# A change to a kernel

A Trainium2 kernel in raw Bass. Each change is traced through the code before it is run; then its result is given, and at the end why.

## The inputs

From the reference program:

~~~python
D_MODEL = 1024
BATCH = 1
SEQ = 256
DEPTH = 2
DEC_BATCH = 8
DEC_SEQ = 4
PAST_LEN = 256
PAGE_SIZE = 128
POOL_WIDTH = D_MODEL // 4
POOL_WINDOWS = (2, 4, 8, 16)
POOL_GROUPS = len(POOL_WINDOWS)
POOL_GROUP_WIDTH = POOL_WIDTH // POOL_GROUPS
POOL_BUF = max(POOL_WINDOWS) - 1
CONV_WIDTH = D_MODEL // 4
CONV_K = 31
CONV_BUF = CONV_K - 1
ATT_HEADS = 4
ATT_HEAD_DIM = D_MODEL // 8
ATT_WIDTH = ATT_HEADS * ATT_HEAD_DIM
ROT_DIM = ATT_HEAD_DIM // 4
ROPE_THETA = 500000.0
MOBA_BLOCK = 256
MOBA_TOPK = 3
MOBA_QUERY_ROWS = 128
MIX_WIDTH = POOL_WIDTH + CONV_WIDTH + ATT_WIDTH
IN_WIDTH = POOL_WIDTH + 2 * CONV_WIDTH + 3 * ATT_WIDTH
N_MEM = 256
MEM_HEADS = 4
MEM_HEAD_DIM = D_MODEL // MEM_HEADS
D_FF = ((8 * D_MODEL // 3 + 127) // 128) * 128
EPS = 1e-6
kernel_name = 'hybrid_pool_conv_moba_decoder_step'
~~~

The reference program's inputs, by name, type and shape:

~~~text
x_prompt: float32 [1, 256, 1024]
x_sample: float32 [8, 4, 1024]
cache_att_k: float32 [2, 20, 128, 4, 128]
cache_att_v: float32 [2, 20, 128, 4, 128]
cache_mem_k: float32 [2, 8, 256, 4, 256]
cache_mem_v: float32 [2, 8, 256, 4, 256]
state_pool: float32 [2, 8, 15, 256]
state_conv: float32 [2, 8, 30, 256]
page_table: int32 [8, 2]
mem_prompt: float32 [1, 256, 1024]
ln_ffn1: float32 [2, 1024]
w_ffn1_in: float32 [2, 1024, 5632]
w_ffn1_out: float32 [2, 2816, 1024]
ln_mix: float32 [2, 1024]
w_in: float32 [2, 1024, 2304]
pool_w: float32 [2, 4, 64, 64]
pool_scale: float32 [2, 256]
conv_dw_w: float32 [2, 31, 256]
conv_dw_b: float32 [2, 256]
conv_ln_g: float32 [2, 256]
conv_ln_b: float32 [2, 256]
conv_pw_w: float32 [2, 256, 256]
conv_pw_b: float32 [2, 256]
att_q_norm: float32 [2, 128]
att_k_norm: float32 [2, 128]
w_out: float32 [2, 1024, 1024]
ln_cross: float32 [2, 1024]
ln_mem: float32 [2, 1024]
w_cq: float32 [2, 1024, 1024]
w_ckv: float32 [2, 1024, 2048]
cq_norm: float32 [2, 256]
ck_norm: float32 [2, 256]
w_co: float32 [2, 1024, 1024]
ln_ffn2: float32 [2, 1024]
w_ffn2_in: float32 [2, 1024, 5632]
w_ffn2_out: float32 [2, 2816, 1024]
~~~

## The kernel

This version passes the check below. Parts that the changes do not touch are left out, as marked.

~~~python
from contextlib import ExitStack
import numpy as np
import concourse.bass as bass
from concourse import mybir
F32 = mybir.dt.float32
F32R = mybir.dt.float32r
I32 = mybir.dt.int32
ACT = mybir.ActivationFunctionType
ALU = mybir.AluOpType
AX = mybir.AxisListType
P = 128
D_MODEL, SEQ, DEPTH, SAMPLES, NEW, PAST, PAGE = 1024, 256, 2, 8, 4, 256, 128
TS = SAMPLES * NEW
T = SEQ + TS
KD = D_MODEL // P
D_FF = ((8 * D_MODEL // 3 + 127) // 128) * 128
KF = D_FF // P
POOL_W, CONV_W, HEADS, DH = 256, 256, 4, 128
ATT_W = HEADS * DH
WINDOWS = (2, 4, 8, 16)
PBUF, CONV_K = max(WINDOWS) - 1, 31
CBUF = CONV_K - 1
# ... lines 23 to 27 left out
PX = PBUF + SEQ + SAMPLES * (PBUF + NEW)
CX = CBUF + SEQ + SAMPLES * (CBUF + NEW)
# ... lines 30 to 32 left out
for _name, _n in (("ident", P), ("causal", P), ("own", TS), ("pick", 2 * KD - 1), ("inv_win", 2), ("inv_first", 2 * max(WINDOWS)), ("cos", T), ("sin", T), ("swap", ROPE_DIM)):
    COLS[_name] = (_at, _at + _n)
    _at += _n
N_CONST = _at
PROWS = {}
_at = 0
for _name, _n in (("ln_ffn1", 8), ("ln_mix", 8), ("ln_cross", 8), ("ln_mem", 8), ("ln_ffn2", 8), ("pool_scale", 2),
                  ("conv_dw_b", 2), ("conv_ln_g", 2), ("conv_ln_b", 2), ("conv_pw_b", 2), ("att_q_norm", 1),
                  ("att_k_norm", 1), ("cq_norm", 2), ("conv_dw_w", 2 * CONV_K)):
    PROWS[_name] = (_at, _n)
    _at += _n
N_PROWS = _at
PARAMS_BY_POOL = ("conv_dw_w", "conv_dw_b", "conv_ln_g", "conv_ln_b", "conv_pw_b")
PARAMS_BY_ACT = tuple(_n for _n in PROWS if _n not in PARAMS_BY_POOL)
CX_ORDER = []
# ... lines 48 to 57 stand in the diff
                        *((_n, 0, 1) for _n in MIX_ORDER), ("wout", 4, 4),
                        ("cq", 4, 4), ("ckv", 8, 0), *((_n, 0, 1) for _n in CX_ORDER), ("co", 4, 4), ("f2in", KF, KF),
                        ("f2out", 12, 4)):
    if _nu:
        UNITS[_name] = _u
    TURNS.setdefault(_name, []).extend(range(_t, _t + _nt))
    _u += _nu
    _t += _nt
N_UNITS = _u
RING_UNITS = N_UNITS + N_UNITS % 2
N_TURNS = _t
assert N_TURNS % 2 == 0
ROPE_ORDER = (0, 2, 1, 3)
FIRST = 0
UNIT = 2048
OUT_PARTS = (8, 8, KF - 16)
def shape_constants():
# ... lines 75 to 80 left out
    cb, ct = np.arange(TS) // NEW, np.arange(TS) % NEW
# ... lines 82 to 87 left out
    for g, win in enumerate(WINDOWS):
        rows = slice(64 * (g % 2), 64 * (g % 2) + 64)
        inv[rows, g // 2] = 1.0 / win
        first[rows, g // 2, :] = 1.0 / np.minimum(np.arange(max(WINDOWS)) + 1, win)
# ... lines 92 to 95 left out
    pos = np.concatenate([np.arange(SEQ), PAST + np.arange(TS) % NEW]).astype(np.float32)
# ... lines 97 to 101 left out
def trunk_kernel(nc, a, o):
    with ExitStack() as ctx:
# ... lines 104 to 124 left out
        diag = sb("diag", [2, SAMPLES * HEADS, TS])
# ... lines 126 to 136 left out
        sprobs = at("att_sample_probs", [PAST + TS], F32, hl0 + 6144)
        new_probs_t = at("att_new_probs_t", [ROWS], F32, hl0 + 6144 + 4 * (PAST + TS))
# ... lines 139 to 146 left out
        qk_squares = at("qk_squares", [KD, T], F32, y_at)
# ... lines 148 to 153 left out
        norm_r = sb("norm_r", [T])
# ... lines 155 to 158 left out
        conv_a = at("conv_a", [2, T], F32, kv_at + 8192)
        conv_gate = at("conv_gate", [2, T], F32, kv_at + 8192 + 8 * T)
# ... lines 161 to 170 left out
        tap_products = at("tap_products", [TS, CONV_K], F32, kt_at + 8192)
# ... lines 172 to 185 left out
        v_t = az("v_t", [HEADS, T])
        k_tok = az("k_tok", [3, ATT_W])
        v_tok = az("v_tok", [3, ATT_W])
        pxt = az("pool_ext", [2, PX])
        cxt = az("conv_ext", [2, CX])
        pool_d = az("pool_diff", [2, PX])
        fresh = az("fresh", [4, TS])
# ... lines 193 to 204 left out
        M = ctx.enter_context(nc.psum_tensor("fixed", [P, 4, 512], F32))
        SCORES, STAT, OUTS, NEWS = 0, 1, 2, 3
# ... lines 207 to 210 left out
        acc_ready, acc_free = sem("acc_ready"), sem("acc_free")
# ... lines 212 to 219 left out
        gate_ready, zsq_ready, rq_ready, z_normed, z_done = (
            sem(n) for n in ("gate_ready", "zsq_ready", "rq_ready", "z_normed", "z_done"))
        mixer_idle, mixer_params, states_in = sem("mixer_idle"), sem("mixer_params"), sem("states_in")
        tiles_free, out_landed, carry_landed = sem("tiles_free"), sem("out_landed"), sem("carry_landed")
        pooled, fresh_ready = sem("pooled"), sem("fresh_ready")
# ... lines 225 to 228 left out
        kt_whole, act_passed, dve_passed = sem("kt_whole"), sem("act_passed"), sem("dve_passed")
        prm_ready, gate_in = sem("prm_ready"), sem("gate_in")
        r_ready, pool_in, y_rounded = sem("r_ready"), sem("pool_in"), sem("y_rounded")
# ... lines 232 to 242 left out
        sp_passed, pool_passed, pe_passed = sem("sp_passed"), sem("pool_passed"), sem("pe_passed")
        x_sample_rows = mem_kt[0:TS, 1, 0:4, :].rearrange("p k c -> p (k c)")
# ... lines 245 to 250 left out
        def ap(t, offset, dims, parts=P, part0=0):
            full = t[part0:part0 + parts]
            return bass.AP(tensor=full.tensor, offset=full.offset + offset, ap=[[full.ap[0][0], parts], *dims])
# ... lines 254 to 258 left out
        def conv_new(c):
            return cxt[:, c, CBUF + SEQ:].rearrange("p (b r) -> p b r", b=SAMPLES)
# ... lines 261 to 264 left out
        def diagonal(c):
            return ap(diag, c * SAMPLES * HEADS * TS, [[HEADS * TS + NEW, SAMPLES], [TS, HEADS], [1, NEW]])
        def spread_q(dve, att):
            for d in range(1 if att else 2):
                src = ap(z, (0 if att else d * T) + SEQ, [[NEW, SAMPLES], [T if att else 2 * T, HEADS], [1, NEW]])
                last = dve.tensor_copy(diagonal(d), src)
            last.then_inc(q_diag_ready, 1)
# ... lines 272 to 275 left out
        def head_rows(h):
            return slice(TS * h, TS * h + TS)
        def normalise_probs(dve, L, exp_sem, exp_value, tile, parts, done):
# ... lines 279 to 281 left out
            for h in range(HEADS):
                for c, s in enumerate(parts):
                    dve.tensor_scalar(tile[:, h, s], tile[:, h, s], sm(48 + 2 * h + c), None, ALU.mult).then_inc(done, 1)
# ... lines 285 to 293 left out
        def passed(L, i, t):
            return turn_value(L, i, t) + 2
        def release(u):
# ... lines 297 to 306 left out
            name = [n for n in UNITS if UNITS[n] <= prev and (n.startswith("f") or n in ("win", "wout", "cq", "ckv", "co"))][-1]
# ... lines 308 to 343 left out
        def _(sp):
# ... lines 345 to 349 left out
            def load(L, i, u, src, nk=8, gates=False):
                sp.wait_ge(lo_ready, half_value(L, i, u, 1))
                sp.sem_inc(sp_passed, 1)
# ... lines 353 to 373 left out
            with sp.Fori(0, DEPTH) as L:
                ffn_in(L, "f1in", a["w_ffn1_in"])
                ffn_out(L, "f1out", a["w_ffn1_out"])
                square(L, "win", a["w_in"], WIN_COLUMNS)
# ... lines 378 to 385 left out
            sp.dma_start(o["y_sample"].rearrange("b t d -> (b t) d"), y_rows[0:TS, 2, :]).then_inc(final_landed, 16)
            sp.wait_ge(final_landed, 32)
        @block.gpsimd
        def _(pool):
# ... lines 390 to 394 left out
            pool.dma_start(o["s_pool"][:, :, 0:PBUF - NEW, :], a["state_pool"][:, :, NEW:PBUF, :]).then_inc(carry_landed, 16)
            pool.dma_start(o["s_conv"][:, :, 0:CBUF - NEW, :], a["state_conv"][:, :, NEW:CBUF, :]).then_inc(carry_landed, 16)
# ... lines 397 to 399 left out
            def pooling(c):
                def add(out, a, b):
                    return pool.tensor_tensor(out, a, b, ALU.add)
                e = pxt[:, c, :]
# ... lines 404 to 406 left out
                w, w0 = slice(PBUF, PX), slice(PBUF, PBUF + max(WINDOWS))
# ... lines 408 to 420 left out
                for g, s in zip(sums, (low, high)):
                    pool.tensor_scalar(pool_diff(c)[s, w], g[s, w], inv[s, :], None, ALU.mult)
                pool.drain()
                for g, s in zip(sums, (low, high)):
                    pool.tensor_tensor(pool_diff(c)[s, w0], g[s, w0], first[s, :], ALU.mult)
# ... lines 426 to 429 left out
            with pool.Fori(0, DEPTH) as L:
                pool.wait_ge(mixer_idle, L + 1)
                for g in range(4):
                    s = slice(64 * (g % 2), 64 * (g % 2) + 64)
                    pool.dma_start(pool_w[s, g // 2, s], a["pool_w"][L, g]).then_inc(mixer_params, 16)
                pool.dma_start(pw_w[:, :, :], a["conv_pw_w"][L].rearrange("(k p) c -> p k c", p=P)).then_inc(mixer_params, 16)
                pool.dma_start(ck_gain[:, :], a["ck_norm"][L].partition_broadcast(P)).then_inc(mixer_params, 16)
                pool.dma_start(pool_rows[0:120, :], a["state_pool"][L].rearrange("b r c -> (b r) c")).then_inc(states_in, 16)
                pool.dma_start(conv_rows[0:120, :, :], a["state_conv"][L].rearrange("(n b) r c -> (b r) n c", n=2)).then_inc(states_in, 16)
                for n in range(2):
                    load_pages(pool, L, n, page_numbers(pool, n))
                pool.wait_ge(pool_in, L + 1)
                pool.sem_inc(pool_passed, 1)
                for c in range(2):
                    pooling(c)
                pool.sem_inc(pooled, 1)
                for c in range(2):
                    windows = ap(cxt, c * CX + CBUF + SEQ, [[CBUF + NEW, SAMPLES], [1, NEW], [1, CONV_K]])
                    taps = ap(prm, PROWS["conv_dw_w"][0] + c, [[0, SAMPLES], [0, NEW], [2, CONV_K]])
                    products = ap(tap_products, 0, [[NEW * CONV_K, SAMPLES], [CONV_K, NEW], [1, CONV_K]])
                    pool.tensor_tensor(products, windows, taps, ALU.mult)
                    pool.drain()
                    left = CONV_K
                    while left > 1:
                        half = (left + 1) // 2
                        first = ap(tap_products, 0, [[CONV_K, TS], [1, left - half]])
                        pool.tensor_tensor(first, first, ap(tap_products, half, [[CONV_K, TS], [1, left - half]]), ALU.add)
                        pool.drain()
                        left = half
                    pool.tensor_scalar(conv_acc[:, c, SEQ:T], ap(tap_products, 0, [[CONV_K, TS]]), par("conv_dw_b", c), None, ALU.add)
                    pool.drain()
                pool.sem_inc(conv_new_done, 1)
                for b in (2, 3, 6, 7):
# ... lines 463 to 467 left out
                    pool.sem_inc(pool_passed, 1)
                    load_pages(pool, L, SAMPLES + b, numbers)
                pool.wait_ge(acc_free, passed(L, 0, TURNS["state_out"][0]))
                for name, tile in (("att_k", k_tok), ("att_v", v_tok)):
                    pool.dma_start(o["p_" + name][L].rearrange("o (c p) h d -> p (o c) (h d)", p=P), tile[:, 0:2, :]).then_inc(out_landed, 16)
                    pool.dma_start(o["s_" + name][L].rearrange("b t h d -> (b t) (h d)"), tile[0:TS, 2, :]).then_inc(out_landed, 16)
                pool.dma_start(o["s_pool"][L][:, PBUF - NEW:PBUF, :], sstate[0:TS, 0:POOL_W]).then_inc(out_landed, 16)
                pool.dma_start(o["s_conv"][L][:, CBUF - NEW:CBUF, :], sstate[0:TS, POOL_W:]).then_inc(out_landed, 16)
                pool.dma_start(o["p_pool"][L, 0], pstate[0:PBUF, 0, :]).then_inc(out_landed, 16)
                pool.dma_start(o["p_conv"][L, 0], pstate[0:CBUF, 1, :]).then_inc(out_landed, 16)
                pool.wait_ge(out_landed, L * 160 + 128)
                pool.sem_inc(tiles_free, 1)
                pool.wait_ge(conv_silu, L + 1)
                for n in range(2 * SAMPLES):
# ... lines 482 to 484 left out
                    elif b < 2:
                        pool.wait_ge(acc_ready, passed(L, 0, TURNS["mem_k"][2 * (n - 2) + 1]))
# ... lines 487 to 490 left out
                    pool.sem_inc(pool_passed, 1)
# ... lines 492 to 495 left out
                pool.wait_ge(acc_free, passed(L, 0, TURNS["ckv"][7]))
# ... lines 497 to 499 left out
                pool.sem_inc(tiles_free, 1)
            pool.wait_ge(carry_landed, 32)
        @block.scalar
        def _(act):
            def copy(out, in_):
                return act.activation(out, in_, ACT.Copy)
            def split(L, i, u, base=0):
# ... lines 507 to 509 left out
                if kind == "turn":
                    act.wait_ge(acc_ready, passed(L, i, n_before))
# ... lines 512 to 517 left out
            def norm_in(L, n, m):
                if n == 0:
                    act.wait_ge(acc_free, passed(L, 0, -1))
                else:
                    act.wait_ge(acc_free, passed(L, 0, TURNS[("", "f1out", "wout", "co")[n]][m]))
                for k in (2 * m, 2 * m + 1):
                    act.activation(h_hi[:, k, :], x[:, k, :], ACT.Copy, scale=par(NORMS[n], k)).then_inc(x_rounded, 1)
                act.activation(x_squares[:, 2 * m:2 * m + 2, :], x[:, 2 * m:2 * m + 2, :], ACT.Square).then_inc(sq_ready, 1)
            def norm_root(L, n):
                act.wait_ge(stat_ready, L * 4 + n + 1)
                act.activation(norm_r[:, :], M[:, STAT, 0:T], ACT.Sqrt, bias=eps, scale=1.0 / D_MODEL).then_inc(root_ready, 1)
# ... lines 529 to 551 left out
            for c in range(2):
                act.activation(norm_tmp[:, 4 * c:4 * c + 4, 0:256], rows_in[:, 0, c, :], ACT.Square, accum_out=sm(1 + c))
# ... lines 554 to 557 left out
            with act.Fori(0, DEPTH) as L:
# ... lines 559 to 563 left out
                def key_half(L, t, n, out):
                    act.wait_ge(acc_ready, passed(L, 0, t))
                    copy(out, G[:, t % 2, 0, :]).then_inc(kt_half, 1)
                def att_keys(b):
                    t = TURNS["att_k"][b]
                    numbers = page_numbers(act, b + 2)
                    if b >= 2:
                        act.wait_ge(score_done, L * 16 + b - 1)
                        act.sem_inc(act_passed, 1)
                    act.wait_ge(acc_ready, passed(L, 0, t))
                    act.sem_inc(act_passed, 1)
                    copy(att_kt[:, b % 2, :, :].rearrange("p h c -> p (h c)"), G[:, t % 2, :, :].rearrange("p e c -> p (e c)")).then_inc(kt_whole, 1)
                    load_pages(act, L, b + 2, numbers)
                    act.drain()
                    act.wait_ge(acc_free, passed(L, 0, t - 1))
                    act.sem_inc(acc_free, 1)
                def prompt_exp(h):
                    act.wait_ge(p_bias, L * 2 + 1)
                    for c, s in ((0, slice(0, 128)), (1, slice(128, 384))):
                        act.activation(probs[:, h, s], probs[:, h, s], ACT.Exp, bias=sm(16 + 2 * h + c), scale=DH ** -0.5,
                                       accum_out=sm(24 + 2 * h + c)).then_inc(p_exp, 1)
                for n in range(9):
# ... lines 586 to 598 stand in the diff
                    if n == 7:
                        for b in range(4):
                            att_keys(b)
                            if b == 2:
                                prompt_exp(0)
                                prompt_exp(1)
                    if n == 8:
                        prompt_exp(2)
                        prompt_exp(3)
                        for b in range(4, SAMPLES):
                            att_keys(b)
                act.wait_ge(s_bias, L * 2 + 1)
                act.activation(sprobs[:, :], sprobs[:, :], ACT.Exp, bias=sm(5), scale=DH ** -0.5, accum_out=sm(6)).then_inc(s_exp, 1)
                act.wait_ge(ln_centred, L + 1)
                act.activation(conv_sq[:, :, :], conv_acc[:, :, :], ACT.Square).then_inc(ln_sq, 1)
                t = TURNS["pool"][0]
                act.wait_ge(acc_ready, passed(L, 0, t))
# ... lines 616 to 618 left out
                act.activation(norm_r[:, :], M[:, STAT, 0:T], ACT.Sqrt, bias=eps, scale=1.0 / CONV_W).then_inc(ln_root, 1)
                for b in (4, 5):
                    numbers = page_numbers(act, b)
                    act.wait_ge(v_used, L * (2 * SAMPLES) + b - 4 + 1)
                    act.sem_inc(act_passed, 1)
                    load_pages(act, L, SAMPLES + b, numbers)
                act.wait_ge(ln_out, L + 1)
                for c in range(2):
                    last = act.activation(conv_act[:, c, :], conv_acc[:, c, :], ACT.Silu, bias=par("conv_ln_b", c))
                last.then_inc(conv_silu, 1)
                t = TURNS["pw"][0]
                act.wait_ge(acc_ready, passed(L, 0, t))
# ... lines 631 to 643 left out
                act.wait_ge(acc_ready, passed(L, 0, TURNS["cq"][3]))
                for j in range(4):
                    act.wait_ge(acc_free, passed(L, 0, TURNS["cq"][j]))
                    act.activation(squares[:, 2 * j:2 * j + 2, :], z[:, 2 * j:2 * j + 2, :], ACT.Square).then_inc(zsq_ready, 1)
                for n in range(4):
                    t = TURNS["ckv"][n]
                    split(L, 0, UNITS["ckv"] + n + 1)
                    for c in range(2):
                        act.wait_ge(acc_ready, passed(L, 0, t))
                        act.activation(G[:, t % 2, c, 256:512], G[:, t % 2, c, 0:MDH], ACT.Square,
                                       accum_out=sm(32 + 4 * c + n)).then_inc(mk_sq, 1)
                    if n == 0:
                        t = TURNS["cq_stat"][0]
                        act.wait_ge(acc_ready, passed(L, 0, t))
# ... lines 658 to 679 left out
                for j in range(2):
# ... lines 681 to 684 left out
                    act.wait_ge(acc_ready, passed(L, 0, t))
                    copy(y_hi[:, 4 * j:4 * j + 4, 0:SEQ].rearrange("p (e k) t -> p e k t", e=2),
# ... lines 687 to 694 left out
        def _(dve):
            def tt(out, in0, in1, op):
                return dve.tensor_tensor(out, in0, in1, op)
            def stt(out, in0, scalar, in1, op0, op1):
                return dve.scalar_tensor_tensor(out, in0, scalar, in1, op0, op1)
            def split(L, i, u):
                n = chunks_of(u) * 128
                for half in range(2):
                    s = slice(half * n, half * n + n)
                    dve.wait_ge(hi_ready, half_value(L, i, u, half))
                    tt(w_lo[:, u % 2, s], raw[:, u % 2, s], w_hi[:, u % 2, s].bitcast(F32), ALU.subtract
                       ).then_inc(lo_ready, half_inc(u, half))
            def hi_lo(items, done, first_step=None):
                n = len(items)
                for k in range(n + 2):
# ... lines 710 to 714 left out
                    if k >= 2:
                        _, src, hi, lo = items[k - 2]
                        done(tt(lo, src, hi.bitcast(F32), ALU.subtract), k - 2)
# ... lines 718 to 720 left out
            def norm_in(L, n, m):
                for k in (2 * m, 2 * m + 1):
                    dve.wait_ge(x_rounded, L * 32 + 8 * n + k + 1)
                    stt(h_lo[:, k, :], x[:, k, :], par(NORMS[n], k), h_hi[:, k, :].bitcast(F32), ALU.mult, ALU.subtract).then_inc(h_ready, 1)
                if m > 0:
                    dve.wait_ge(sq_ready, L * 16 + 4 * n + m + 1)
                    ins = tt(x_squares[:, 0:2, :], x_squares[:, 0:2, :], x_squares[:, 2 * m:2 * m + 2, :], ALU.add)
# ... lines 728 to 731 left out
            def norm_root(L, n):
                dve.wait_ge(root_ready, L * 4 + n + 1)
                dve.reciprocal(norm_r[:, :], norm_r[:, :])
                dve.drain()
            def scaled(out, in_):
                return tt(out, in_, ap(norm_r, 0, [[0, 2], [1, T]]), ALU.mult)
            def free(ins):
                return ins.then_inc(acc_free, 1)
            def acc(L, t, i=0):
                dve.wait_ge(acc_ready, passed(L, i, t))
                return G[:, t % 2, :, :]
            def residual(L, t, m, scale):
                pair = acc(L, t)
                free(stt(x[:, 2 * m:2 * m + 2, :], pair[:, :, 0:T], scale, x[:, 2 * m:2 * m + 2, :], ALU.mult, ALU.add))
            def ffn(L, which, fin, fout):
                u0, t0 = UNITS[fin], TURNS[fin][0]
                def pair_in(i):
                    for j in range(2):
# ... lines 750 to 754 left out
                        scaled(gate_up[:, :, :], pair[:, :, 0:T]).then_inc(gate_scaled, 1)
                        free(dve.drain())
                        dve.wait_ge(silu_ready, L * (2 * KF) + i * 2 + (which * KF + j + 1))
                        tt(gate_up[:, 1, :], gate_up[:, 0, :], gate_up[:, 1, :], ALU.mult)
# ... lines 759 to 763 left out
                        tt(lo, gate_up[:, 1, :], hi.bitcast(F32), ALU.subtract).then_inc(g_ready, 1)
# ... lines 765 to 776 left out
            dve.sem_inc(acc_free, 2)
            dve.sem_inc(lo_ready, 4)
            dve.sem_inc(mixer_idle, 1)
            for n in range(10):
                if n == 6:
# ... lines 782 to 784 left out
                    for c in range(2):
                        dve.tensor_scalar(rows_in[:, 0, c, :], rows_in[:, 0, c, :], sm(3 + c), None, ALU.mult).then_inc(mem_norm, 1)
                dve.wait_ge(start_turned, n + 1)
                bank = M[:, n % 4, :]
                if n == 4:
                    ins = dve.tensor_copy(x[:, :, SEQ:T], bank[:, 0:KD * TS].rearrange("p (k t) -> p k t", k=KD))
                elif n == 5:
                    ins = dve.tensor_copy(prm_all[:, :, :], bank[:, 0:2 * N_PROWS].rearrange("p (l r) -> p l r", l=2))
                else:
                    k = 2 * (n % 6)
                    dst = mem_t[:, k:k + 2, :] if n >= 6 else x[:, k:k + 2, 0:SEQ]
# ... lines 796 to 798 left out
            with dve.Fori(0, DEPTH) as L:
# ... lines 800 to 805 left out
                dve.memset(pxt[:, :, 0:PBUF], 0.0)
                dve.memset(cxt[:, :, 0:CBUF], 0.0)
                def pool_new(c):
                    return pxt[:, c, PBUF + SEQ:].rearrange("p (b r) -> p b r", b=SAMPLES)
                pair = acc(L, TURNS["state_in"][0])
                for c in range(2):
                    for half in range(2):
                        dve.tensor_copy(conv_new(c)[:, 4 * half:4 * half + 4, 0:CBUF],
                                        pair[:, 0, 240 * c + 120 * half:240 * c + 120 * half + 120].rearrange("p (b r) -> p b r", b=4))
                    last = dve.tensor_copy(pool_new(c)[:, :, 0:PBUF], pair[:, 1, 120 * c:120 * c + 120].rearrange("p (b r) -> p b r", b=SAMPLES))
                free(last)
                def taps(j0, j1):
                    for j in range(j0, j1):
                        w = PROWS["conv_dw_w"][0] + 2 * j
                        for c in range(2):
                            out, src = conv_acc[:, c, 0:SEQ], cxt[:, c, j:j + SEQ]
                            if j == 0:
                                dve.tensor_scalar(out, src, prm[:, w + c:w + c + 1], par("conv_dw_b", c), ALU.mult, ALU.add)
                            else:
                                stt(out, src, prm[:, w + c:w + c + 1], out, ALU.mult, ALU.add)
                        dve.drain()
                def win(n, j0=0, j1=0):
                    split(L, 0, UNITS["win"] + n + 1)
                    if n == 0:
                        norm_root(L, 1)
                    dve.drain()
                    taps(j0, j1)
# ... lines 833 to 877 stand in the diff
                    sin2 = ap(const, COLS["sin"][0], [[0, 2], [1, T]], ROPE_DIM)
                    free(tt(rope_tmp[0:ROPE_DIM, :, :], pair[0:ROPE_DIM, :, 0:T], sin2, ALU.mult))
                    tt(turned, turned, cos2, ALU.mult)
                    dve.drain()
# ... lines 882 to 891 stand in the diff
                    out = ap(probs, 2 * j * 384, [[384, 2], [256, 2], [1, P]])
                    tt(out, blocks, causal4, ALU.add)
                    free(dve.tensor_copy(probs[:, 2 * j:2 * j + 2, P:2 * P], pair[:, :, P:2 * P]))
                dve.drain()
                peak = small[:, 72:80].rearrange("p (h c) -> p h c", c=2)
                dve.tensor_reduce(peak[:, :, 0], probs[:, :, 0:P], AX.X, ALU.max, negate=True)
# ... lines 898 to 912 stand in the diff
                dve.tensor_copy(sprobs[:, 0:PAST], M[:, SCORES, 0:PAST])
                tt(sprobs[:, PAST:], M[:, NEWS, 0:TS], cc("own"), ALU.add)
                dve.drain()
                dve.tensor_reduce(sm(64), sprobs[:, :], AX.X, ALU.max, negate=True)
                dve.drain()
                dve.tensor_scalar(sm(5), sm(64), DH ** -0.5, None, ALU.mult).then_inc(s_bias, 1)
                dve.wait_ge(acc_free, passed(L, 0, TURNS["att_k"][SAMPLES - 1]))
                dve.sem_inc(dve_passed, 1)
                for c in range(3):
                    n = P if c < 2 else TS
                    pair = acc(L, TURNS["tok"][c])
                    dve.tensor_copy(k_tok[0:n, c, :], pair[0:n, 0, :])
                    last = dve.tensor_copy(v_tok[0:n, c, :], pair[0:n, 1, :])
                    free(last)
                    if c == 0:
# ... lines 928 to 930 left out
                        dve.tensor_scalar(sprobs[:, :], sprobs[:, :], sm(7), None, ALU.mult).then_inc(s_probs, 1)
                dve.wait_ge(ln_sum, L + 1)
                for c in range(2):
                    last = stt(conv_acc[:, c, :], M[:, STAT, 0:T], -1.0 / CONV_W, conv_acc[:, c, :], ALU.mult, ALU.add)
                last.then_inc(ln_centred, 1)
                dve.wait_ge(s_turned, L * 2 + 1)
                spread_p(dve)
                dve.tensor_copy(new_probs_t[0:TS, :], M[0:TS, SCORES, PAST:PAST + ROWS]).then_inc(s_probs_t, 1)
                pair = acc(L, TURNS["pool"][0])
                dve.wait_ge(y_rounded, L * 4 + 2)
                for c in range(2):
                    last = stt(y_lo[:, c, :], pair[:, c, 0:T], par("pool_scale", c), y_hi[:, c, :].bitcast(F32), ALU.mult, ALU.subtract
                               ).then_inc(y_ready, 1)
                free(dve.drain())
                pair = acc(L, TURNS["state_out"][0])
                dve.tensor_copy(sstate[0:TS, :], pair[0:TS, 0, :])
                dve.tensor_copy(pstate[0:PBUF, 0, :], pair[0:PBUF, 1, 0:256])
                free(dve.tensor_copy(pstate[0:CBUF, 1, :], pair[0:CBUF, 1, 256:512]))
                dve.wait_ge(ln_root, L + 1)
                dve.reciprocal(norm_r[:, :], norm_r[:, :])
                dve.drain()
                for c in range(2):
                    last = stt(conv_acc[:, c, :], conv_acc[:, c, :], par("conv_ln_g", c), norm_r[:, :], ALU.mult, ALU.mult)
                last.then_inc(ln_out, 1)
                for j in range(2):
                    pair = acc(L, TURNS["att_o"][j])
                    s = slice(4 + 2 * j, 6 + 2 * j)
                    dve.tensor_copy(y_hi[:, s, 0:SEQ], pair[:, :, 0:SEQ])
                    dve.drain()
                    free(tt(y_lo[:, s, 0:SEQ], pair[:, :, 0:SEQ], y_hi[:, s, 0:SEQ].bitcast(F32), ALU.subtract))
# ... lines 961 to 965 left out
                free(dve.drain())
# ... lines 967 to 969 left out
                hi, lo = y_hi[:, 4:8, SEQ:T], y_lo[:, 4:8, SEQ:T]
                dve.tensor_copy(hi, new)
                dve.drain()
                tt(lo, new, hi.bitcast(F32), ALU.subtract).then_inc(y_ready, 1)
                free(dve.drain())
# ... lines 975 to 980 left out
                for n in range(4):
# ... lines 982 to 984 left out
                    for k in (range(0, 2), range(2, 5), range(5, 8), ())[n]:
                        dve.wait_ge(m_rounded, L * 8 + k + 1)
                        stt(y_lo[:, k, 0:N_MEM], mem_t[:, k, :], par("ln_mem", k), y_hi[:, k, 0:N_MEM].bitcast(F32), ALU.mult, ALU.subtract
# ... lines 988 to 991 left out
                    free(scaled(z[:, 2 * n:2 * n + 2, :], pair[:, :, 0:T]))
                def ckv_out(n):
                    pair = acc(L, TURNS["ckv"][n])
                    if n < HEADS:
                        dve.wait_ge(mk_sq, L * 8 + 2 * n + 2)
                        free(dve.tensor_copy(mk[:, :, n * MDH:(n + 1) * MDH], pair[:, :, 0:MDH]))
                    else:
                        free(dve.tensor_copy(mv[:, :, (n - HEADS) * MDH:(n - HEADS + 1) * MDH], pair[:, :, 0:MDH]))
                for n in range(4):
                    split(L, 0, UNITS["ckv"] + n + 1)
                    ckv_out(n)
                    if n == 0:
# ... lines 1004 to 1006 left out
                        free(dve.drain())
                    for b in (2 * n, 2 * n + 1):
                        if b == 1:
                            for j in range(2):
                                pair = acc(L, TURNS["cq_root"][j])
                                for e in range(2):
                                    for d in range(2):
                                        k = 4 * j + 2 * e + d
                                        last = stt(z[:, k, :], z[:, k, :], par("cq_norm", d), pair[:, e, 0:T], ALU.mult, ALU.mult)
                                free(last)
                            dve.drain()
                            dve.sem_inc(z_done, 1)
                            spread_q(dve, att=False)
                        for half in range(2):
# ... lines 1021 to 1024 left out
                            free(dve.tensor_copy(mem_kt[:, b % 2, 4 * half + 2:4 * half + 4, :].rearrange("p h c -> p (h c)"), pair[:, 1, :]))
# ... lines 1026 to 1029 left out
                for c in range(2):
                    for h in range(HEADS):
                        s = slice(h * MDH, (h + 1) * MDH)
                        stt(mk[:, c, s], mk[:, c, s], sm(56 + 4 * c + h), ck_gain[:, :], ALU.mult, ALU.mult).then_inc(mk_ready, 1)
# ... lines 1034 to 1037 left out
                dve.tensor_scalar(sm(5), sm(64), MDH ** -0.5, None, ALU.mult).then_inc(s_bias, 1)
# ... lines 1039 to 1041 left out
                dve.tensor_scalar(cx_sprobs[:, :], cx_sprobs[:, :], sm(7), None, ALU.mult).then_inc(s_probs, 1)
                split(L, 0, UNITS["ckv"] + 6)
                ckv_out(5)
                for j in range(2):
                    pair = acc(L, TURNS["mkt"][j])
                    free(dve.tensor_copy(mkt[:, 4 * j:4 * j + 4, :].rearrange("p (e k) t -> p e k t", e=2),
# ... lines 1048 to 1052 left out
                for j in range(2):
# ... lines 1054 to 1057 left out
                    dve.tensor_scalar(sm(16 + 4 * j, 4), sm(72 + 4 * j, 4), MDH ** -0.5, None, ALU.mult).then_inc(cx_bias, 1)
                for j in range(2):
                    dve.wait_ge(p_exp, L * 16 + 8 + 4 * j + 4)
                    free(dve.reciprocal(sm(48 + 4 * j, 4), sm(24 + 4 * j, 4)))
                dve.drain()
                for h in range(HEADS):
                    for c in range(2):
                        s = slice(256 * c, 256 * c + 256)
                        dve.tensor_scalar(cx_probs[:, h, s], cx_probs[:, h, s], sm(48 + 2 * h + c), None, ALU.mult).then_inc(p_probs, 1)
                split(L, 0, UNITS["co"])
                ckv_out(7)
                for j in range(2):
                    pair = acc(L, TURNS["cx_pt"][j])
                    free(dve.tensor_copy(cx_probs_t[:, 2 * j:2 * j + 2, :], pair))
                for j in range(2):
                    pair = acc(L, TURNS["cx_o"][j]).rearrange("p e (k t) -> p e k t", k=2)
                    hi = y_hi[:, 4 * j:4 * j + 4, 0:SEQ].rearrange("p (e k) t -> p e k t", e=2)
                    lo = y_lo[:, 4 * j:4 * j + 4, 0:SEQ].rearrange("p (e k) t -> p e k t", e=2)
                    dve.wait_ge(cx_hi, L * 2 + j + 1)
                    free(tt(lo, pair, hi.bitcast(F32), ALU.subtract))
                new = acc(L, TURNS["cx_so"][0])[:, 0, 0:2 * ROWS].rearrange("p (d h r) -> p h d r", d=2, h=HEADS)
                hi, lo = (y[:, :, SEQ:T].rearrange("p (h d) r -> p h d r", d=2) for y in (y_hi, y_lo))
                dve.tensor_copy(hi, new)
                dve.drain()
                last = tt(lo, new, hi.bitcast(F32), ALU.subtract)
                last.then_inc(y_ready, 1)
                free(dve.drain())
# ... lines 1085 to 1090 left out
                dve.sem_inc(mixer_idle, 1)
                dve.wait_ge(tiles_free, 2 * L + 2)
                ffn(L, 1, "f2in", "f2out")
            for c in range(3):
                n = P if c < 2 else TS
# ... lines 1096 to 1099 left out
        def _(pe):
            def mm(out, lhsT, rhs, start=True, stop=True, **kw):
                return pe.matmul(out, lhsT, rhs, start=start, stop=stop, **kw)
            def take(L, t, i=0):
                pe.wait_ge(acc_free, turn_value(L, i, t))
                return G[:, t % 2, :, :]
            def unit(L, i, u, pair, rhs, first=True, last=True, nk=8, k0=0, tokens=T, wait=None):
                for k in range(nk):
# ... lines 1108 to 1112 left out
                    for m in range(2):
# ... lines 1114 to 1117 left out
                        ins = mm(out, w_lo[:, u % 2, s], r_hi, False, last and k == nk - 1)
                return ins.then_inc(acc_ready if last else unit_used, 1)
# ... lines 1120 to 1146 left out
            pe.sem_inc(acc_ready, 2)
            pe.wait_ge(const_landed, 16)
            pe.wait_ge(x_landed, 32)
            for n in range(10):
                if n >= 4:
                    pe.wait_ge(start_taken, n - 3)
                if n == 4:
                    for k in range(KD):
                        ins = turn(M[:, n % 4, k * TS:(k + 1) * TS], x_sample_rows[:, k * P:(k + 1) * P], TS)
# ... lines 1156 to 1170 left out
            with pe.Fori(0, DEPTH) as L:
                ffn(L, 0, 0, "f1in", "f1out")
                pair = take(L, TURNS["state_in"][0])
# ... lines 1174 to 1179 left out
                def win(n):
                    pair = take(L, TURNS["win"][n])
                    unit(L, 0, UNITS["win"] + n, pair, h, wait=h_wait(L, 1))
                    if n == 0:
                        norm(L, 1)
                def att_scores(b):
                    pe.wait_ge(kt_whole, L * SAMPLES + b + 1)
                    for hd in range(HEADS):
                        ins = mm(M[head_rows(hd), SCORES, 0:PAST], diag[:, 0, b * HEADS + hd, :], att_kt[:, b % 2, hd, :],
                                 b == 0, b == SAMPLES - 1, skip_group_check=True)
                    ins.then_inc(score_done, 1)
                def att_turned(b):
                    pair = take(L, TURNS["att_k"][b])
                    pe.wait_ge(kv_sem(False, b), kv_value(L, False, b))
                    for hd in range(HEADS):
                        for c in range(PAGES):
                            col = 256 * (hd % 2) + P * c
                            ins = turn(pair[:, hd // 2, col:col + P], att_kv[:, b % 2, c, hd * P:(hd + 1) * P])
                    ins.then_inc(acc_ready, 1)
# ... lines 1199 to 1205 stand in the diff
                    if k % 2 == 0:
# ... lines 1207 to 1231 stand in the diff
                        hd = 2 * j + e
# ... lines 1233 to 1238 stand in the diff
                win(8)
                att_keys(2)
                att_keys(3)
                for j in range(2):
                    pair = take(L, TURNS["att_pt"][j])
                    pe.wait_ge(p_probs, L * 16 + 4 * j + 4)
                    for e in range(2):
                        hd = 2 * j + e
                        turn(pair[:, e, 0:P], probs[:, hd, 0:P])
                        turn(pair[:, e, P:2 * P], probs[:, hd, P:2 * P])
                        ins = turn(pair[:, e, 2 * P:3 * P], probs[:, hd, 2 * P:3 * P])
                    ins.then_inc(acc_ready, 1)
                att_keys(4)
                att_keys(5)
                for hd in range(HEADS):
                    ins = mm(M[head_rows(hd), NEWS, 0:TS], z[:, hd, SEQ:T], z[:, HEADS + hd, SEQ:T])
# ... lines 1255 to 1258 left out
                for c in range(3):
                    pair = take(L, TURNS["tok"][c])
                    n = P if c < 2 else TS
                    for hd in range(HEADS):
                        turn(pair[0:n, 0, hd * P:(hd + 1) * P], z[:, HEADS + hd, c * P:c * P + n])
                        ins = turn(pair[0:n, 1, hd * P:(hd + 1) * P], v_t[:, hd, c * P:c * P + n])
# ... lines 1265 to 1273 left out
                turn(M[0:TS, SCORES, 2 * P:3 * P], sprobs[:, 2 * P:]).then_inc(s_turned, 1)
# ... lines 1275 to 1277 left out
                for c in range(2):
                    d = pool_diff(c)
                    mm(pair[:, c, 0:SEQ], pool_w[:, c, :], d[:, PBUF:PBUF + SEQ])
                    new = d[:, PBUF + SEQ:].rearrange("p (b r) -> p b r", b=SAMPLES)[:, :, PBUF:]
                    ins = mm(pair[:, c, SEQ:T].rearrange("p (b t) -> p b t", b=SAMPLES), pool_w[:, c, :], new)
                ins.then_inc(acc_ready, 1)
                pair = take(L, TURNS["state_out"][0])
                pe.wait_ge(fresh_ready, L + 1)
                for k in range(4):
                    turn(pair[0:TS, 0, k * P:(k + 1) * P], fresh[:, k, :])
                for c in range(2):
                    turn(pair[0:PBUF, 1, c * P:(c + 1) * P], pxt[:, c, SEQ:SEQ + PBUF])
                    ins = turn(pair[0:CBUF, 1, 256 + c * P:256 + (c + 1) * P], cxt[:, c, SEQ:SEQ + CBUF])
# ... lines 1291 to 1296 left out
                pe.sem_inc(pe_passed, 1)
                for hd in range(HEADS):
                    mm(M[head_rows(hd), OUTS, 0:DH], new_probs_t[0:TS, head_rows(hd)], v_tok[0:TS, 2, hd * DH:(hd + 1) * DH], True, False,
# ... lines 1300 to 1311 left out
                for j in range(2):
                    pair = take(L, TURNS["att_o"][j])
                    pe.wait_ge(acc_free, passed(L, 0, TURNS["att_pt"][j]))
                    for e in range(2):
# ... lines 1316 to 1318 left out
                        mm(pair[:, e, P:SEQ], v_tok[:, 0, s], probs_t[:, hd, P:SEQ], True, False)
                        ins = mm(pair[:, e, P:SEQ], v_tok[:, 1, s], probs_t[:, hd, SEQ:384], False, True)
# ... lines 1321 to 1367 left out
                def mem_scores(b):
                    pe.wait_ge(acc_free, passed(L, 0, TURNS["mem_k"][2 * b + 1]))
# ... lines 1370 to 1384 left out
                for n in range(4):
                    ckv(n)
                    if n == 0:
                        pair = take(L, TURNS["cq_stat"][0])
                        for k in range(KD):
                            if k % 2 == 0:
                                pe.wait_ge(zsq_ready, L * 8 + 4 + k // 2 + 1)
# ... lines 1392 to 1424 left out
                pe.wait_ge(acc_free, passed(L, 0, TURNS["mkt"][1]))
# ... lines 1426 to 1448 left out
                for j in range(2):
# ... lines 1450 to 1453 left out
                    pe.wait_ge(acc_free, passed(L, 0, TURNS["cx_pt"][j]))
# ... lines 1455 to 1467 left out
                pe.wait_ge(acc_free, passed(L, 0, TURNS["cx_o"][1]))
# ... lines 1469 to 1472 left out
            pe.wait_ge(acc_free, N_TURNS * DEPTH + 2)
            for c in range(3):
                if c == 2:
                    pe.wait_ge(rows_ready, 1)
                n = P if c < 2 else TS
# ... lines 1478 to 1480 left out
_OUTS = {
    "y_prompt": (1, SEQ, D_MODEL), "y_sample": (SAMPLES, NEW, D_MODEL),
    "p_att_k": (DEPTH, 1, SEQ, HEADS, DH), "p_att_v": (DEPTH, 1, SEQ, HEADS, DH),
    "p_mem_k": (DEPTH, 1, N_MEM, HEADS, MDH), "p_mem_v": (DEPTH, 1, N_MEM, HEADS, MDH),
    "p_pool": (DEPTH, 1, PBUF, POOL_W), "p_conv": (DEPTH, 1, CBUF, CONV_W),
    "s_att_k": (DEPTH, SAMPLES, NEW, HEADS, DH), "s_att_v": (DEPTH, SAMPLES, NEW, HEADS, DH),
    "s_pool": (DEPTH, SAMPLES, PBUF, POOL_W), "s_conv": (DEPTH, SAMPLES, CBUF, CONV_W),
# ... lines 1488 to 1501 left out
~~~

## The check

Each version is built for the chip and then run in the instruction-level simulator with its race detector on. The run must end, and the outputs must be finite and agree with the reference within bounds. A version can fail by a data race, a semaphore race, a deadlock, NaN or inf, wrong values, a read of memory that it has not written, or a refusal by the build. The simulator fills memory that was never written with NaN and refuses most reads of bytes that still belong to an earlier tile.

## Change 1, to the kernel above

~~~diff
--- before.py
+++ after.py
@@ -48,10 +48,10 @@
 for _n in range(4):
     CX_ORDER += ["ckv"] + (["cq_stat"] + ["mem_k"] * 2 + ["cq_root"] * 2 + ["mem_k"] * 2 if _n == 0 else ["mem_k"] * 4)
 CX_ORDER += ["ckv", "ckv", "mkt", "mkt", "ckv", "cx_s", "cx_s", "ckv", "cx_pt", "cx_pt", "cx_o", "cx_o", "cx_so"]
-MIX_ORDER = (["state_in"] + ["win"] * 6 + ["qk_stat", "win"] + ["qk_root"] * 4 + ["win"] + ["rope"] * 2 + ["att_k"] + ["rope"] * 2 + ["att_s", "att_k", "att_s"]
+MIX_ORDER = (["state_in"] + ["win"] * 4 + ["qk_stat", "win"] + ["qk_root"] * 4 + ["win"] + ["rope"] * 4 + ["win"] + ["att_s"] * 2 + ["win", "att_k", "att_k"]
              + ["att_k"] * 2 + ["win"] + ["att_k"] * 2 + ["att_pt"] * 2 + ["att_k"] * 2 + ["tok"] * 3 + ["pool", "state_out"]
              + ["att_o"] * 2 + ["pw", "att_so"])
-WIN_COLUMNS = (1, 2, 3, 4, 5, 6, 0, 7, 8)
+WIN_COLUMNS = (3, 4, 5, 6, 1, 2, 0, 7, 8)
 UNITS, TURNS = {}, {}
 _u = _t = 0
 for _name, _nu, _nt in (("f1in", KF, KF), ("f1out", 12, 4), ("win", 9, 0),
@@ -586,13 +586,13 @@
                     split(L, 0, UNITS["win"] + n + 1)
                     if n == 0:
                         norm_root(L, 1)
-                    if n == 2:
+                    if n == 6:
                         act.wait_ge(gate_in, L + 1)
                         act.activation(conv_gate[:, :, :], conv_gate[:, :, :], ACT.Sigmoid).then_inc(gate_ready, 1)
-                    if 3 <= n <= 6:
+                    if 1 <= n <= 4:
                         act.wait_ge(acc_free, passed(L, 0, TURNS["win"][n - 1]))
-                        act.activation(qk_squares[:, 2 * n - 6:2 * n - 4, :], z[:, 2 * n - 6:2 * n - 4, :], ACT.Square).then_inc(zsq_ready, 1)
-                    if n == 6:
+                        act.activation(qk_squares[:, 2 * n - 2:2 * n, :], z[:, 2 * n - 2:2 * n, :], ACT.Square).then_inc(zsq_ready, 1)
+                    if n == 4:
                         t = TURNS["qk_stat"][0]
                         act.wait_ge(acc_ready, passed(L, 0, t))
                         act.activation(qk_rms[0:KD, :], G[0:KD, t % 2, 0, 0:T], ACT.Sqrt, bias=small[0:KD, 0:1], scale=1.0 / DH).then_inc(rq_ready, 1)
@@ -833,45 +833,22 @@
                     if n == 8:
                         dve.wait_ge(acc_free, passed(L, 0, TURNS["win"][n] - 1))
                     return acc(L, TURNS["win"][n])
-                free(scaled(conv_a[:, :, :], win(0)[:, :, 0:T]))
-                free(scaled(conv_gate[:, :, :], win(1)[:, :, 0:T]))
-                dve.drain()
-                dve.sem_inc(gate_in, 1)
-                free(scaled(z[:, 0:2, :], win(2)[:, :, 0:T]))
-                dve.wait_ge(gate_ready, L + 1)
-                tt(cxt[:, :, CBUF:CBUF + SEQ], conv_a[:, :, 0:SEQ], conv_gate[:, :, 0:SEQ], ALU.mult)
-                tt(fresh[:, 2:4, :], conv_a[:, :, SEQ:T], conv_gate[:, :, SEQ:T], ALU.mult)
-                dve.drain()
-                for c in range(2):
-                    last = dve.tensor_copy(conv_new(c)[:, :, CBUF:], fresh[:, 2 + c, :].rearrange("p (b t) -> p b t", b=SAMPLES))
-                last.then_inc(fresh_ready, 1)
-                for n in range(3, 6):
-                    free(scaled(z[:, 2 * n - 4:2 * n - 2, :], win(n, 3 * n - 9, 3 * n - 6)[:, :, 0:T]))
-                taps(9, 12)
+                for n in range(4):
+                    free(scaled(z[:, 2 * n:2 * n + 2, :], win(n)[:, :, 0:T]))
                 dve.wait_ge(rq_ready, L * 2 + 1)
                 acc(L, TURNS["qk_stat"][0])
                 dve.reciprocal(qk_rms[0:KD, :], qk_rms[0:KD, :]).then_inc(r_ready, 1)
                 free(dve.drain())
-                pair = win(6)
-                tt(pxt[:, :, PBUF:PBUF + SEQ], pair[:, :, 0:SEQ], ap(norm_r, 0, [[0, 2], [1, SEQ]]), ALU.mult)
-                free(tt(fresh[:, 0:2, :], pair[:, :, SEQ:T], ap(norm_r, SEQ, [[0, 2], [1, TS]]), ALU.mult))
-                dve.drain()
-                for c in range(2):
-                    dve.tensor_copy(pool_new(c)[:, :, PBUF:], fresh[:, c, :].rearrange("p (b t) -> p b t", b=SAMPLES))
-                dve.drain()
-                dve.sem_inc(pool_in, 1)
+                free(scaled(conv_a[:, :, :], win(4)[:, :, 0:T]))
                 for j in range(4):
                     pair = acc(L, TURNS["qk_root"][j])
                     stt(z[:, 2 * j:2 * j + 2, :], z[:, 2 * j:2 * j + 2, :], par("att_q_norm" if j < 2 else "att_k_norm"), pair[:, :, 0:T],
                         ALU.mult, ALU.mult).then_inc(z_normed, 1)
                     free(dve.drain())
-                    if j < 3:
-                        taps(12 + j, 13 + j)
-                free(scaled(v_t[:, 0:2, :], win(7, 15, 19)[:, :, 0:T]))
+                free(scaled(conv_gate[:, :, :], win(5)[:, :, 0:T]))
+                dve.drain()
+                dve.sem_inc(gate_in, 1)
                 for place, j in enumerate(ROPE_ORDER):
-                    if place == 2:
-                        dve.wait_ge(acc_free, passed(L, 0, TURNS["att_k"][0]))
-                        dve.sem_inc(dve_passed, 1)
                     pair = acc(L, TURNS["rope"][place])
                     turned = z[0:ROPE_DIM, 2 * j:2 * j + 2, :]
                     cos2 = ap(const, COLS["cos"][0], [[0, 2], [1, T]], ROPE_DIM)
@@ -882,10 +859,22 @@
                     tt(turned, turned, rope_tmp[0:ROPE_DIM, :, :], ALU.add).then_inc(z_done, 1)
                     dve.drain()
                 spread_q(dve, att=True)
-                for j in range(2):
-                    if j == 1:
-                        dve.wait_ge(acc_free, passed(L, 0, TURNS["att_k"][1]))
-                        dve.sem_inc(dve_passed, 1)
+                pair = win(6)
+                tt(pxt[:, :, PBUF:PBUF + SEQ], pair[:, :, 0:SEQ], ap(norm_r, 0, [[0, 2], [1, SEQ]]), ALU.mult)
+                free(tt(fresh[:, 0:2, :], pair[:, :, SEQ:T], ap(norm_r, SEQ, [[0, 2], [1, TS]]), ALU.mult))
+                dve.drain()
+                for c in range(2):
+                    dve.tensor_copy(pool_new(c)[:, :, PBUF:], fresh[:, c, :].rearrange("p (b t) -> p b t", b=SAMPLES))
+                dve.drain()
+                dve.sem_inc(pool_in, 1)
+                dve.wait_ge(gate_ready, L + 1)
+                tt(cxt[:, :, CBUF:CBUF + SEQ], conv_a[:, :, 0:SEQ], conv_gate[:, :, 0:SEQ], ALU.mult)
+                tt(fresh[:, 2:4, :], conv_a[:, :, SEQ:T], conv_gate[:, :, SEQ:T], ALU.mult)
+                dve.drain()
+                for c in range(2):
+                    last = dve.tensor_copy(conv_new(c)[:, :, CBUF:], fresh[:, 2 + c, :].rearrange("p (b t) -> p b t", b=SAMPLES))
+                last.then_inc(fresh_ready, 1)
+                for j in range(2):
                     pair = acc(L, TURNS["att_s"][j])
                     blocks = pair.rearrange("p e (n c) -> p e n c", n=2)[:, :, :, 0:P]
                     causal4 = ap(const, COLS["causal"][0], [[0, 2], [0, 2], [1, P]])
@@ -898,15 +887,16 @@
                 dve.tensor_reduce(peak[:, :, 1], probs[:, :, P:384], AX.X, ALU.max, negate=True)
                 dve.drain()
                 dve.tensor_scalar(sm(16, 8), sm(72, 8), DH ** -0.5, None, ALU.mult).then_inc(p_bias, 2)
-                taps(19, 27)
-                free(scaled(v_t[:, 2:4, :], win(8)[:, :, 0:T]))
+                free(scaled(v_t[:, 0:2, :], win(7, 0, 2)[:, :, 0:T]))
+                taps(2, 16)
+                free(scaled(v_t[:, 2:4, :], win(8, 16, 18)[:, :, 0:T]))
                 normalise_probs(dve, L, p_exp, L * 16 + 8, probs, (slice(0, P), slice(P, 384)), p_probs)
                 dve.wait_ge(acc_free, passed(L, 0, TURNS["att_k"][5]))
                 dve.sem_inc(dve_passed, 1)
                 for j in range(2):
                     pair = acc(L, TURNS["att_pt"][j])
                     free(dve.tensor_copy(probs_t[:, 2 * j:2 * j + 2, :], pair[:, :, 0:384]))
-                taps(27, CONV_K)
+                taps(18, CONV_K)
                 dve.sem_inc(conv_done, 1)
                 dve.wait_ge(news_done, L + 1)
                 dve.wait_ge(score_done, L * (2 * SAMPLES) + SAMPLES)
@@ -1199,7 +1189,7 @@
                 def att_keys(b):
                     att_scores(b)
                     att_turned(b + 2)
-                for n in range(6):
+                for n in range(4):
                     win(n)
                 pair = take(L, TURNS["qk_stat"][0])
                 for k in range(KD):
@@ -1207,25 +1197,22 @@
                         pe.wait_ge(zsq_ready, L * 8 + k // 2 + 1)
                     ins = mm(pair[0:KD, 0, 0:T], into_row(k), qk_squares[:, k, :], k == 0, k == KD - 1)
                 ins.then_inc(acc_ready, 1)
-                win(6)
+                win(4)
                 pe.wait_ge(r_ready, L * 2 + 1)
                 for j in range(4):
                     pair = take(L, TURNS["qk_root"][j])
                     for e in range(2):
                         ins = mm(pair[:, e, 0:T], from_row(2 * j + e), qk_rms[0:KD, :])
                     ins.then_inc(acc_ready, 1)
-                win(7)
+                win(5)
                 for place, j in enumerate(ROPE_ORDER):
                     pair = take(L, TURNS["rope"][place])
                     pe.wait_ge(z_normed, L * 4 + j + 1)
                     for e in range(2):
                         ins = mm(pair[0:ROPE_DIM, e, 0:T], cc("swap"), z[:, 2 * j + e, :])
                     ins.then_inc(acc_ready, 1)
-                    if place == 1:
-                        att_turned(0)
-                for j in range(2):
-                    if j == 1:
-                        att_turned(1)
+                win(6)
+                for j in range(2):
                     pair = take(L, TURNS["att_s"][j])
                     pe.wait_ge(z_done, L * 5 + 2 * j + 2)
                     for e in range(2):
@@ -1233,6 +1220,9 @@
                         mm(pair[:, e, 0:P], z[:, hd, 0:P], z[:, HEADS + hd, 0:P])
                         ins = mm(pair[:, e, P:384], z[:, hd, P:SEQ], z[:, HEADS + hd, 0:SEQ])
                     ins.then_inc(acc_ready, 1)
+                win(7)
+                att_turned(0)
+                att_turned(1)
                 pe.wait_ge(q_diag_ready, L * 2 + 1)
                 att_keys(0)
                 att_keys(1)
~~~

### Trace

1. The hunks in order.
 - Hunk 1 permutes `MIX_ORDER` and sets `WIN_COLUMNS` to `(3,4,5,6,1,2,0,7,8)`.
 - Hunk 2 (ScalarE) moves the sigmoid to n == 6, the squares to n = 1..4 and the rms root to n == 4. It touches `gate_in`, `gate_ready`, `zsq_ready`, `rq_ready`.
 - Hunk 3 (VectorE) takes q/k first, then conv_a, the q/k norm, conv_gate. Two `dve_passed` waits in rope go.
 - Hunk 4 (VectorE) puts the pool input, `pool_in`, the gate product into `cxt` and `fresh_ready` after rope. The att_s wait for att_k goes.
 - Hunk 5 (VectorE) starts the taps at `win(7, 0, 2)`.
 - Hunks 6 to 8 (TensorE) reorder win, qk_stat, rope, att_s and att_turned to match.

2. Are the turn counts kept? Old prefix: 1+6+1+1+4+1+2+1+2+3 = 22. New prefix: 1+4+1+1+4+1+4+1+2+1+2 = 22. The win turns are 4+1+1+1+1 plus one later = 9. The att_k turns number 2 in each prefix. Turn parity and `N_TURNS` hold.

3. Do columns and destinations agree? Positions 0..3 carry blocks 3,4,5,6 into z[0:8], 4 and 5 carry blocks 1 and 2 into `conv_a` and `conv_gate`, 6 carries block 0 into `pxt`, and 7 and 8 go to `v_t`. The old positions 2..5, 0, 1, 6, 7, 8 carried the same blocks to the same places. Values match.

4. Does the q/k norm deadlock? ScalarE at n = 1 squares z[0:2] after win 0 is freed; at n = 4 it squares z[6:8] after win 3 is freed. `zsq_ready` thus reaches 4 in the group, which TensorE needs for k = 6, 7. VectorE frees win 3 and waits for `rq_ready`. ScalarE n = 4 splits unit 5 first, the other slot holder being unit 3, already consumed by win(3). TensorE win(4) needs the low part of unit 4, made in VectorE's `win(3)`. `r_ready` then releases qk_root, whose first turn follows the freed qk_stat and whose second follows win 4, freed before the `qk_root` loop. This closes.

5. Does the gate deadlock? ScalarE n = 6 splits unit 7 and then waits for `gate_in`. Unit 7 shares a slot with unit 5, used by TensorE win(5) before rope. VectorE `win(5)` needs the high part of unit 6 from ScalarE n = 5, which needs only win(4). VectorE then raises `gate_in`, so the sigmoid runs while rope proceeds. VectorE `win(6)` needs unit 7, already split, and `gate_ready` comes from the sigmoid. No cycle.

6. Does att_k deadlock? Order: win 7, att_k 0, att_k 1, att_k 2, att_k 3, win 8. VectorE `win(7, 0, 2)` splits unit 8 after ScalarE n = 7 split it, then frees win 7. ScalarE `att_keys(0)` waits for att_k 0, copies, waits for the win 7 free and increments. `att_keys(2)` waits for scores of sample 0, which TensorE issues after `q_diag_ready`, raised after rope. `prompt_exp(0)` needs `p_bias`, raised before win 7. Win 8 waits on VectorE for the preceding att_k frees through the n == 8 branch. The removed VectorE waits belonged to the att_k turns that stood inside rope and att_s; none stands there now. The waiters on `dve_passed`, if any, are in lines left out.

7. Who orders the reads of `cxt`? VectorE writes three parts: the history `conv_new(c)[..., 0:CBUF]` at state_in, the prompt part `cxt[:, :, CBUF:CBUF + SEQ]`, and the new sample rows `dve.tensor_copy(conv_new(c)[:, :, CBUF:], ...)` with `last.then_inc(fresh_ready, 1)`. The prompt part is read by `taps`, now starting at win 7 on the same engine, behind the product and several drains. That reader is safe. TensorE's state_out has `pe.wait_ge(fresh_ready, L + 1)`. That too is safe.

8. The third reader is GpSimd. Its windows start at `c * CX + CBUF + SEQ` with dims `[[CBUF + NEW, SAMPLES], [1, NEW], [1, CONV_K]]`. For sample 0 and t = 0 they cover columns 0..30 of a 34-column block; column 30 is the first new row. For t = 3 they cover 3..33. So every window includes at least one of the four columns the VectorE copy writes.

9. Which wait precedes that read? The printed GpSimd lines run without a gap: `pool.wait_ge(pool_in, L + 1)`, `pool.sem_inc(pool_passed, 1)`, `pooling(c)` twice, `pool.sem_inc(pooled, 1)`, then the windows and `pool.tensor_tensor(products, windows, taps, ALU.mult)`. No wait on `fresh_ready` stands there. Parts of `pooling`'s body are left out; its printed lines work on `pxt`, `pool_diff`, the window `sums` and constants.

10. Before the change, VectorE copied into `conv_new` right after win 2, and `pool_in` came after win 6, several drains later. So `pool_in` = L + 1 also vouched for `cxt`. After the change VectorE does `dve.sem_inc(pool_in, 1)`, and only then waits for `gate_ready`, forms the product into `fresh[:, 2:4]`, drains and copies into `conv_new`.

11. Could something else order them? GpSimd's two pooling passes take time, so the copy may land earlier in practice, but elapsed time is no edge. The Trainium skill's architecture overview says engines run independently and synchronise only through semaphores. On trip L = 0 `pool_in` = 1 admits GpSimd while the `cxt` copies are still to be issued; on L = 1, `pool_in` = 2 does the same. A race detector that works from semaphores sees a VectorE write and a GpSimd read of the same SBUF bytes with no edge.

12. Remaining places. `conv_a` and `conv_gate` stay live longer, but page loads 2 and 3 on GpSimd follow in its queue, and their waits are in lines left out. The GpSimd `conv_acc` write covers SEQ:T and the VectorE taps cover 0:SEQ, so they stay disjoint.

13. Weighing: turn order, splits and semaphore counts all hold, so the kernel should run to its end. The one fault is the unordered `cxt` access of steps 8 to 11, present on every schedule as a missing edge. Timing may well hide it from the values, so the forecast is a data race report rather than wrong numbers.

Verdict before the run: it fails with a data race (chance of passing: 7 in 100).

### Result

The version failed with a data race.

~~~text
RaceCondition: Single-core race (core 0)
READ(conv_ext_111) without proper synchronization with prior op WRITE(conv_ext_111) which is DVE instruction #253, but this READ is only synchronized with DVE instructions through #250.
Prior Instruction I-3103 : DVE TensorCopy out=[dt.float32@conv_ext_111_set+316:[[1116, 128], [34, 8], [1, 4]]] in=[dt.float32@fresh_113_set+64:[[128, 128], [1, 32]]] 
Current Instruction I-801 :  PL TensorTensor out=[dt.float32@tap_products_100_set:[[992, 128], [1, 992]]] in=[dt.float32@conv_ext_111_set+286:[[1116, 128], [34, 8], [1, 4], [1, 31]], dt.float32@params_55_set+54:[[116, 128], [0, 8], [0, 4], [2, 31]]] op=AluOpType.mult 
~~~

## Trying a fix

Steps 8 to 11 found it. The READ at `conv_ext` +286 is GpSimd's `windows`; the WRITE at +316, DVE #253, is the c = 0 copy into `conv_new`. `pool_in` covers DVE only through #250. Raising it after the copies also orders `conv_a` and `conv_gate` reads before later GpSimd work.

~~~diff
--- before.py
+++ after.py
@@ -867,5 +867,4 @@
                     dve.tensor_copy(pool_new(c)[:, :, PBUF:], fresh[:, c, :].rearrange("p (b t) -> p b t", b=SAMPLES))
                 dve.drain()
-                dve.sem_inc(pool_in, 1)
                 dve.wait_ge(gate_ready, L + 1)
                 tt(cxt[:, :, CBUF:CBUF + SEQ], conv_a[:, :, 0:SEQ], conv_gate[:, :, 0:SEQ], ALU.mult)
@@ -875,4 +874,6 @@
                     last = dve.tensor_copy(conv_new(c)[:, :, CBUF:], fresh[:, 2 + c, :].rearrange("p (b t) -> p b t", b=SAMPLES))
                 last.then_inc(fresh_ready, 1)
+                dve.drain()
+                dve.sem_inc(pool_in, 1)
                 for j in range(2):
                     pair = acc(L, TURNS["att_s"][j])
~~~

The drain and the later `pool_in` put both `conv_new` copies, and the earlier `pxt` writes, before GpSimd's reads. The count stays one per trip. `gate_ready` comes from ScalarE after `gate_in` and needs nothing that GpSimd does after its `pool_in` wait, so no cycle is seen. The remaining risk is a second fault in left-out lines, such as a buffer placed over `conv_a` or a waiter on `dve_passed`; it is judged moderate to small. Chance of passing: 83 in 100.

The patched version passed the check.

The pass confirms that the later `pool_in` closes the race and that its wait for `gate_ready` brings no deadlock; the patched version was not run on a chip. It orders more than needed: `pooling` reads `pxt` but now waits for the gate product too, which gives up that overlap. A wait on `fresh_ready` just before the windows should keep it. The doubts about left-out buffers and `dve_passed` were guesses, and the argument that no cycle arises rested partly on the left-out body of ScalarE's `split`.

## Why change 1 failed

The rule comes from the Trainium skill's architecture overview: engines are independent and synchronise only through semaphores, so an increment vouches only for the work that it follows. Before the change, the copies into `conv_new` preceded `dve.sem_inc(pool_in, 1)`, with drains between, and that protected the tap products.

A chip lacks the edge too. A sigmoid or copy that came after the read would give stale tap products for the new tokens, though the two pooling passes may often hide it.

The trace in hindsight. The forecast was right; steps 8 to 10 decided it.

Step 1 is false in one detail: hunk 3 removes one wait in rope, not two. It is a wait on `acc_free` followed by an increment of `dve_passed`; the other such pair stood in att_s and goes in hunk 4. Step 7 counts three writes of `cxt` by VectorE and misses `dve.memset(cxt[:, :, 0:CBUF], 0.0)`. The forecast rests on neither.

Steps 4 to 6 rest partly on the left-out bodies of `split`, `unit` and `release`, and step 12 on left-out page-load waits. The failing run settles neither step 6 nor step 12. The patched version keeps the turn order and passes, which settles the deadlock doubts for that version in the simulator. It also brings no report on `conv_a` or `conv_gate`. Step 13's view that the values might survive the race was not tested.

To carry over. When a reordering moves a semaphore increment ahead of reads or writes it used to follow, list every buffer its waiters read or write afterwards, not only the one it is named for. Here `pool_in` had also been guarding the new rows of `cxt`.
